# A change to a kernel

A Trainium2 kernel in raw Bass. Each change is traced through the code before it is run; then its result is given, and at the end why.

## The inputs

From the reference program:

~~~python
D_MODEL = 1024
BATCH = 1
SEQ = 256
DEPTH = 2
MIX_WIDTH = D_MODEL
A_HEADS = 8
A_HEAD_DIM = 64
IDX_HEADS = 8
IDX_DIM = 64
TOPK_MAX = 256
Q_BLOCK = 128
B_HEADS = 4
B_KEY_DIM = 64
B_VAL_DIM = 128
GATE_RANK = 16
GATE_TAU = 16.0
CHUNK = 64
D_FF = 2816
N_EXPERTS = 8
TOP_K_EXPERTS = 2
MOE_BLOCK = 256
N_DENSE = (DEPTH + 1) // 2
N_MOE = DEPTH // 2
DN_ALPHA = (2 * DEPTH) ** 0.25
DN_BETA = (8 * DEPTH) ** -0.25
NORM_EPS = 1e-5
A_Q_W = A_HEADS * A_HEAD_DIM
A_K_W = A_HEAD_DIM
A_V_W = A_HEAD_DIM
I_Q_W = IDX_HEADS * IDX_DIM
I_K_W = IDX_DIM
I_W_W = IDX_HEADS
B_Q_W = B_HEADS * B_KEY_DIM
B_K_W = B_HEADS * B_KEY_DIM
B_V_W = B_HEADS * B_VAL_DIM
B_G_W = B_HEADS * B_VAL_DIM
B_A_W = GATE_RANK
SEG_WIDTHS = (A_Q_W, A_K_W, A_V_W, I_Q_W, I_K_W, I_W_W, B_Q_W, B_K_W, B_V_W, B_G_W, B_A_W)
VALUE_SEGS = (2, 8)
PROJ_WIDTH = A_Q_W + A_K_W + A_V_W + I_Q_W + I_K_W + I_W_W + B_Q_W + B_K_W + B_V_W + B_G_W + B_A_W
kernel_name = 'hybrid_dsa_gla_deepnorm_moe'
def setup_inputs(seed: int = 0) -> dict:
    key = jax.random.key(seed)
    ks = jax.random.split(key, 20)
    f32 = jnp.float32
    nrm = lambda k, shape: jax.random.normal(k, shape, f32)
    col_scale = jnp.concatenate([
        jnp.full((w,), DN_BETA if i in VALUE_SEGS else 1.0, f32) for i, w in enumerate(SEG_WIDTHS)])
    return {
        'x': nrm(ks[0], (BATCH, SEQ, D_MODEL)),
        'c': nrm(ks[1], (BATCH, D_MODEL)),
        'w_in': nrm(ks[2], (DEPTH, D_MODEL, PROJ_WIDTH)) * (D_MODEL ** -0.5) * col_scale,
        'w_a2': nrm(ks[3], (DEPTH, GATE_RANK, B_HEADS * B_KEY_DIM)) * (GATE_RANK ** -0.5),
        'b_a': 0.1 * nrm(ks[4], (DEPTH, B_HEADS * B_KEY_DIM)),
        'gla_norm_g': 1.0 + 0.1 * nrm(ks[5], (DEPTH, B_VAL_DIM)),
        'w_out': nrm(ks[6], (DEPTH, MIX_WIDTH, D_MODEL)) * (MIX_WIDTH ** -0.5) * DN_BETA,
        'w_mod': nrm(ks[7], (DEPTH, D_MODEL, 6 * D_MODEL)) * (D_MODEL ** -0.5) * 0.1,
        'b_mod': 0.01 * nrm(ks[8], (DEPTH, 6 * D_MODEL)),
        'ln_g': 1.0 + 0.1 * nrm(ks[9], (DEPTH, 2, D_MODEL)),
        'ln_b': 0.02 * nrm(ks[10], (DEPTH, 2, D_MODEL)),
        'ffn_w_gate': nrm(ks[11], (N_DENSE, D_MODEL, D_FF)) * (D_MODEL ** -0.5),
        'ffn_w_up': nrm(ks[12], (N_DENSE, D_MODEL, D_FF)) * (D_MODEL ** -0.5),
        'ffn_w_down': nrm(ks[13], (N_DENSE, D_FF, D_MODEL)) * (D_FF ** -0.5) * DN_BETA,
        'w_router': nrm(ks[14], (N_MOE, D_MODEL, N_EXPERTS)) * (D_MODEL ** -0.5),
        'b_router': 0.01 * nrm(ks[15], (N_MOE, N_EXPERTS)),
        'moe_w_gate': nrm(ks[16], (N_MOE, N_EXPERTS, D_MODEL, D_FF)) * (D_MODEL ** -0.5),
        'moe_w_up': nrm(ks[17], (N_MOE, N_EXPERTS, D_MODEL, D_FF)) * (D_MODEL ** -0.5),
        'moe_w_down': nrm(ks[18], (N_MOE, N_EXPERTS, D_FF, D_MODEL)) * (D_FF ** -0.5) * DN_BETA,
    }
def setup_inputs(seed=0):
    import zlib
    import numpy as np
    out = dict(_drawn_inputs(seed))
    spreads = {}
    factors = {'b_a': 4.067, 'b_mod': 2.701, 'b_router': 21.744}
    for name, (base, spread) in spreads.items():
        noise = np.random.default_rng([zlib.crc32(name.encode()), seed]).standard_normal(out[name].shape)
        drawn = base * np.exp(spread * noise) if base else spread * noise
        out[name] = __import__('jax').numpy.asarray(drawn.astype(out[name].dtype))
    for name, factor in factors.items():
        out[name] = (out[name] * factor).astype(out[name].dtype)
    return out
~~~

## The kernel

This version passes the check below. Parts that the changes do not touch are left out, as marked.

~~~python
from contextlib import ExitStack
import concourse.bass as bass
from concourse import mybir
F32 = mybir.dt.float32
F32R = mybir.dt.float32r
I32 = mybir.dt.int32
ALU = mybir.AluOpType
ACT = mybir.ActivationFunctionType
AX = mybir.AxisListType
P = 128
D = 1024
KT = D // P
T = 256
TT = T // P
# ... lines 15 to 20 left out
D_FF = 2816
FC = 256
STEPS = D_FF // FC
NE = 8
CHUNK_AT = (0, 1024, 2048)
CHUNK_W = (1024, 1024, 768)
# ... lines 27 to 29 left out
NRAW = 14
GROUPS = 3
SLOTS = GROUPS * 32
PASSES = -(-T // SLOTS)
# ... lines 34 to 39 stand in the diff
ALPHA = (2 * DEPTH) ** 0.25
EPS = 1e-5
NEG = -1.0e30
FILL = -1.0e38
# ... lines 44 to 69 left out
ROW_BUF = (YC + YC + YC + HF + [YC0, X0 + 4, X0 + 2, X0 + 3] + HF + [X0 + i for i in range(8)] + HF
# ... lines 71 to 78 left out
def hybrid_decoder(nc, x, c, w_in, w_a2, b_a, gla_norm_g, w_out, w_mod, b_mod, ln_g, ln_b,
# ... lines 80 to 82 left out
    with ctx:
        top = [16640]
        def place(name, shape, dt=F32, at=None):
            size = 4
            for n in shape[1:]:
                size *= n
            size = (size + 31) // 32 * 32
            if at is None:
                at = top[0]
                top[0] += size
            return nc.alloc_sbuf_tensor_at(name, shape, dt, offset=at)
# ... lines 94 to 96 left out
        hTH_at = top[0]
        hT_H = place("hT_H", [P, KT, T], F32R)
        hTL_at = top[0]
        hT_L = place("hT_L", [P, KT, T], F32R)
        hfull_at = top[0]
        hfull = place("hfull", [P, KT, T])
        ycat_at = top[0]
        ycat = place("ycat", [P, TT, D])
        rows_at = top[0]
# ... lines 106 to 118 left out
        ident = place("ident", [P, P])
        slot_id = place("slot_id", [P, P])
# ... lines 121 to 126 left out
        cols = place("cols", [P, P])
# ... lines 128 to 151 left out
        over = top[0]
# ... lines 153 to 160 left out
        end = top[0]
# ... lines 162 to 196 left out
        at_sb = place("at_sb", [P, 3, 512])
        assert top[0] <= end, (top[0] - end)
# ... lines 199 to 206 stand in the diff
        v2 = place("v2", [P, 6, TT])
# ... lines 208 to 213 stand in the diff
        top[0] = spare_at
        mod_acc = [place(f"mod_acc{i}", [P, D]) for i in range(2)]
# ... lines 216 to 222 left out
        u_raw = [place(f"u_raw{i}", [P, KT, UNITC], at=at) for i, at in enumerate(u_at)]
        u_low = [place(f"u_low{i}", [P, KT, UNITC], F32R, at=at) for i, at in enumerate(u_at)]
        u_high = [place(f"u_high{i}", [P, KT, UNITC], F32R, at=at) for i, at in enumerate(uh_at)]
# ... lines 226 to 249 stand in the diff
        for name in """const c_ld x_ld stage_ld stage2_ld small_ld rows_ld wa2_ld pads stageT cols_rd cact mod_sum ik row_rd mod_ps modT x_ln xT_ps hfull hT_H hT_L
            brow_ld gn_ld wH wL proj evac idx_ps relu idxacc dve_chain act_chain pool_chain z_ps az decay
# ... lines 252 to 259 stand in the diff
        w_ld = [sem(f"s_w_ld{i}") for i in range(4)]
        f_ld = {k: [sem(f"s_f_ld_{k}{i}") for i in range(3)] for k in "gud"}
        m_ld = [sem(f"s_m_ld{i}") for i in range(NRAW)]
# ... lines 263 to 303 left out
        def _(sp):
# ... lines 305 to 385 left out
            mg, mu, md = moe_w_gate[0], moe_w_up[0], moe_w_down[0]
            sp.wait_ge(s["yT_L"], 8)
            def slot_free(pr, n):
                if not isinstance(pr, int) or pr or n >= NRAW - FIRST:
                    sp.wait_ge(s["m_used"], pr * PER_PAIR + FIRST + n - NRAW + 1 + FREE)
            def load_gate_up(e, pr, n, c):
                f = slice(CHUNK_AT[c], CHUNK_AT[c] + CHUNK_W[c])
# ... lines 393 to 401 stand in the diff
                    if a:
                        slot_free(pr, n + a)
                    first = CHUNK_AT[c] + a * 256
                    sp.dma_start(raw_w[i][:].rearrange("p j d -> p (j d)"),
                                 md[e, first:first + 256, :].rearrange("(p j) d -> p (j d)", j=2)).then_inc(m_ld[i], 16)
# ... lines 407 to 422 left out
            sp.wait_ge(s["npass"], 1)
            npass = sp.value_load(npass_i[0:1, 0:1], min_val=1, max_val=PASSES)
            n_last = sp.value_load(npass_i[0:1, 1:2], min_val=LAST1, max_val=LAST2)
# ... lines 426 to 436 left out
        def _(pool):
            n = [0]
            def link(ins):
                n[0] += 1
                ins.then_inc(s["pool_chain"], 1)
                pool.wait_ge(s["pool_chain"], n[0])
# ... lines 443 to 446 left out
            pool.dma_start(br_row[:], b_router[0:1, :].broadcast_to([P, NE])).then_inc(s["small_ld"], 16)
# ... lines 448 to 459 left out
            link(pool.affine_select(out=ahead[:], in_=ahead[:], compare_op=ALU.is_ge, fill=FILL, base=P,
                                    pattern=[[-1, T]], channel_multiplier=1))
            pool.iota(slot_id[:], pattern=[[1, P]], base=0, channel_multiplier=0, allow_small_or_imprecise_dtypes=True)
# ... lines 463 to 468 stand in the diff
            def load_rows(ph):
                l, k = ph // 2, ph % 2
                pool.dma_start(lng_row[:], ln_g[l, k:k + 1, :].broadcast_to([P, D])).then_inc(s["rows_ld"], 16)
                pool.dma_start(lnb_row[:], ln_b[l, k:k + 1, :].broadcast_to([P, D])).then_inc(s["rows_ld"], 16)
            def norm_power(ph):
                for t in range(TT):
                    pool.wait_ge(s["mv"], ph * TT + t + 1)
                    link(pool.tensor_scalar(veps[:, t:t + 1], mv[:, t, 1:2], EPS, None, ALU.add))
                    rows = pool.tensor_tensor(rstd[:, t:t + 1], veps[:, t:t + 1], half_neg[:, 0:1], ALU.pow)
                    if ph < 3:
                        link(rows)
                        rows = pool.tensor_scalar(shift_n[:, t:t + 1], mv[:, t, 0:1], rstd[:, t:t + 1], -1.0, ALU.mult, ALU.mult)
                    rows.then_inc(s["rstd"], 1)
            def gate_bias(l, a, row):
                pool.dma_start(row[:], b_mod[l:l + 1, a * D:(a + 1) * D].broadcast_to([P, D])).then_inc(s["brow_ld"], 16)
            def mixer(l):
                link(pool.memset(wa2[:], 0.0))
                for q in range(4):
                    pool.dma_start(wa2[BLK * q + RANK:BLK * (q + 1), :], w_a2[l]).then_inc(s["wa2_ld"], 16)
                pool.memset(qfP[:], 0.0)
                pool.memset(qxP[:], 0.0).then_inc(s["pads"], 1)
                if l:
                    pool.wait_ge(s["x_ln"], 4)
                load_rows(2 * l)
                pool.dma_start(gnorm[:], gla_norm_g[l:l + 1, :].broadcast_to([P, B_DV])).then_inc(s["gn_ld"], 16)
                for t in range(TT):
                    pool.wait_ge(s["ssq"], l * TT + t + 1)
                    link(pool.tensor_scalar(rms[:, t, :], ssq[:, t, :], 1.0 / B_DV, EPS, ALU.mult, ALU.add))
                    pool.tensor_tensor(rms[:, t, :], rms[:, t, :], half_neg[:, 4:8], ALU.pow).then_inc(s["rms"], 1)
            pool.wait_ge(s["mod_sum"], 2)
            gate_bias(0, 2, g_row)
            mixer(0)
            norm_power(0)
            gate_bias(0, 5, g_row)
            pool.wait_ge(s["x_ln"], 2)
# ... lines 504 to 517 stand in the diff
        def _(act):
            A = nc.scalar.activation
            n = [0]
            def link(ins):
                n[0] += 1
                ins.then_inc(s["act_chain"], 1)
                act.wait_ge(s["act_chain"], n[0])
            act.wait_ge(s["c_ld"], 16)
            A(c_act[:], c_col[:], ACT.Silu).then_inc(s["cact"], 1)
            def conv_unit(l, u):
# ... lines 528 to 530 left out
                elif l:
                    act.wait_ge(s["f_gu"], 2 * (STEPS - 1))
                dst, src = u_high[(u - PLAIN) % 3], u_raw[u % 4]
                if u == U_KEYS:
                    A(dst[:, :, 0:P], src[:, :, 0:P], ACT.Copy).then_inc(s["wH"], 1)
                else:
                    A(dst[:], src[:], ACT.Copy).then_inc(s["wH"], 1)
# ... lines 538 to 693 left out
            for q in range(STEPS):
                if q + 1 < STEPS:
                    dense_conv_gu(q + 1)
                act.wait_ge(s["f_gu"], 2 * q + 1)
# ... lines 698 to 708 left out
                act.wait_ge(s["f_gu"], 2 * q + 2)
# ... lines 710 to 720 left out
            act.wait_ge(s["f_t"], 2 * STEPS)
            hidden_high(1, 7, hidT10_H)
            mixer(1)
            def silu_chunk(pr, par, cc):
                E, w = pr * 2 + par, HALF[cc % 3]
                act.wait_ge(s["m_used"], pr * PER_PAIR + (FIRST + par * PER_EXPERT + GU_AT[cc] + KT if cc else KT) + FREE)
                if not isinstance(E, int) or E or cc:
                    act.wait_ge(s["m_tH"], E * 9 + 3 * cc)
# ... lines 729 to 770 stand in the diff
            n_last = act.value_load(npass_i[0:1, 1:2], min_val=LAST1, max_val=LAST2)
            with act.Fori(0, n_last) as pr:
                act_expert(pr, 0, False, False)
                act_expert(pr, 1, False, False)
            act_expert(n_last, 0, True, False)
            act.wait_ge(s["modT"], 11)
            act_expert(n_last, 1, True, True)
# ... lines 778 to 784 stand in the diff
        def _(pe):
            mm = nc.tensor.matmul
# ... lines 787 to 791 left out
            def transposed_tokens(src, signal):
                for b in range(4):
# ... lines 794 to 798 left out
                    last.then_inc(s[signal], 1)
# ... lines 800 to 832 left out
            def project(l, u, between=None):
                b = bank[4 + u % 2]
                if u < PLAIN:
                    pe.wait_ge(w_ld[u % 4], unit_landed(l, u))
                    if l and u == U_BQ:
                        for t in range(TT):
                            tok = slice(t * P, (t + 1) * P)
# ... lines 840 to 860 left out
                WH, WL, W = u_high[(u - PLAIN) % 3], u_low[u % 4], u_raw[u % 4]
# ... lines 862 to 865 left out
                if u in (U_BV0, U_BV1, U_BG0, U_BG1):
                    for t in range(TT):
                        tok = slice(t * P, (t + 1) * P)
# ... lines 869 to 885 left out
            def project_out(l, i, kts, tiles=range(TT)):
# ... lines 887 to 889 left out
                for t in tiles:
                    tok, o = slice(t * P, (t + 1) * P), bank[4 + 2 * t + v // 2][:, (v % 2) * 256:(v % 2 + 1) * 256]
# ... lines 892 to 1101 left out
            def tokens_back(i):
# ... lines 1103 to 1105 left out
                last.then_inc(s["xb_ps"], 1)
# ... lines 1107 to 1114 left out
            last.then_inc(s["rt_ps"], 1)
            for i in range(1, 4):
                if i == 3:
                    pe.wait_ge(s["lg_rd"], 1)
                tokens_back(i)
            pe.wait_ge(s["sel"], 1)
            sel = rt[8]
            mm4(bank[7][:, 16:24], upper[:], sel[:, 0, :], start=True, stop=True)
            mm4(bank[7][:, 24:32], ones[:, 0:P], sel[:, 0, :], start=True, stop=False)
# ... lines 1124 to 1142 stand in the diff
                cols = W[:, :, 0:CHUNK_W[c]].rearrange("k m (j r) -> k m j r", r=256)
# ... lines 1144 to 1161 stand in the diff
                        for q in range(4):
                            h, b = q // 2, q % 2
# ... lines 1164 to 1176 stand in the diff
                gather(r, 6 if r % 2 == 0 else 4)
            for k in range(KT):
                if k % 2 == 0:
                    pe.wait_ge(s["xg"], k // 2 + 1)
                gate_up_tile(0, k - FIRST, k, 0, 0)
            pe.wait_ge(s["npass"], 1)
            n_last = pe.value_load(npass_i[0:1, 1:2], min_val=LAST1, max_val=LAST2)
            def pe_expert(pr, par, final, ends):
# ... lines 1185 to 1223 stand in the diff
                        pe.wait_ge(s["m_y1"], n_done + g + 1)
                    for h in range(2):
                        half = slice(64 * h, 64 * h + 64)
                        last = mm(bank[(6, 0)[t] + h][:], last_S[half, g, t * P:(t + 1) * P], y_last[half, g, :],
                                  start=(g == 0), stop=(g == GROUPS - 1))
                        if g == GROUPS - 1:
                            last.then_inc(s["m_sc"], 1)
        @block.vector
        def _(dve):
            V = nc.vector
            n = [0]
            def link(ins):
                n[0] += 1
                ins.then_inc(s["dve_chain"], 1)
                dve.wait_ge(s["dve_chain"], n[0])
# ... lines 1239 to 1287 left out
            def norm_and_modulation(ph):
                base = 48 * ((ph + 1) // 2) + 24 * ((ph + 1) % 2)
# ... lines 1290 to 1300 left out
            def condition_rows(rows):
                for n in rows:
                    m, l, a, k = MOD_ROWS[n]
                    row, acc = mod_row[int(n >= ROWS_MIX1)][ROW_BUF[n]], mod_acc[m % 2][:]
# ... lines 1305 to 1556 left out
            dve.wait_ge(s["f_tH"], 2 * STEPS)
            hidden_low(1, 7, hidT10_L, hidT10_H)
            gate_apply(9, (0, 1), g_row)
            def dense_terms(t):
                dve.wait_ge(s["f_d"], 4 * STEPS - (4 if t == 0 else 0))
                for h in range(2):
                    cc = slice(h * 512, (h + 1) * 512)
                    last = V.tensor_tensor(ycat[:, t, cc], bank[(2, 5)[t] + h][:], g_row[:, cc], ALU.mult)
                link(last)
            layer_norm(1, dense_terms)
# ... lines 1567 to 1573 stand in the diff
            rev = rev8[:].unsqueeze(1).broadcast_to([P, TT, NE])
            for t in range(TT):
                last = V.tensor_tensor(lg[:, t, :], bank[(7, 5)[t]][:, 0:NE], br_row[:], ALU.add)
            last.then_inc(s["lg_rd"], 1)
            dve.wait_ge(s["lg_rd"], 1)
            def first_highest(src, value, mark):
                link(V.tensor_reduce(value, src[:], AX.X, ALU.max))
# ... lines 1581 to 1598 stand in the diff
            link(V.tensor_tensor(rank_m[:], rank[:], sel[:], ALU.mult))
            link(V.memset(rank_tab[:], -1.0))
            V.tensor_scalar(rank_tab[:, :, 1:1 + NE], rank_m[:], -1.0, None, ALU.add)
            for p in range(1, PASSES):
# ... lines 1603 to 1621 stand in the diff
                link(V.tensor_tensor(npass_f[:, 1:2], npass_f[:, 1:2], npass_f[:, 2:3], ALU.add))
            link(V.tensor_scalar(npass_f[:, 2:3], npass_f[:, 1:2], NE / 2.0, -1.0, ALU.mult, ALU.add))
            V.tensor_copy(npass_i[:], npass_f[:, 1:3]).then_inc(s["npass"], 1)
            dve.wait_ge(s["expd"], 1)
# ... lines 1626 to 1636 stand in the diff
                def blocks(g):
                    dve.wait_ge(s["m_hid"], E * 9 + 3 * cc + (g + 1))
                    V.transpose(heT[(par + cc) % 2][:, g, 0:w // 32, :].rearrange("s n c -> s (n c)"), he[:, g, 0:w]).then_inc(s["m_tH"], 1)
                for g in range(GROUPS):
                    dve.wait_ge(s["m_silu"], E * 9 + 3 * cc + g + 1)
                    h = he[:, g, 0:w].rearrange("s (j b c) -> s j b c", b=2, c=32)
                    V.tensor_tensor(h, h, bank[g][:, w:2 * w].rearrange("s (j c b) -> s j b c", b=2, c=32), ALU.mult).then_inc(s["m_hid"], 1)
# ... lines 1644 to 1646 left out
            def expert_rows(E):
                for g in range(GROUPS):
                    dve.wait_ge(s["m_y0"], E * GROUPS + (g + 1))
                    for h in range(2):
# ... lines 1651 to 1681 stand in the diff
            n_last = dve.value_load(npass_i[0:1, 1:2], min_val=LAST1, max_val=LAST2)
            with dve.Fori(0, n_last) as pr:
# ... lines 1684 to 1690 stand in the diff
            for t in range(TT):
                last = V.tensor_scalar(last_G[:, t].rearrange("p g (q s) -> p g q s", q=4),
# ... lines 1693 to 1700 stand in the diff
            dve.wait_ge(s["g3"], 2)
            dve.wait_ge(s["m_used"], n_last * PER_PAIR + FIRST + PER_PAIR - KT + FREE)
            for g in range(GROUPS):
# ... lines 1704 to 1710 stand in the diff
                V.bn_aggr(mv[:, t, :], stats[:, t]).then_inc(s["mv"], 1)
# ... lines 1712 to 1717 left out
            for t in range(TT):
                dve.wait_ge(s["rstd"], 3 * TT + t + 1)
                V.scalar_tensor_tensor(out=x_sb[:, t, :], in0=x_sb[:, t, :], scalar=rstd[:, t:t + 1], in1=lnb_row[:],
                                       op0=ALU.mult, op1=ALU.add).then_inc(s["x_ln"], 1)
# ... lines 1722 to 1739 left out
~~~

## The check

Each version is built for the chip and then run in the instruction-level simulator with its race detector on. The run must end, and the outputs must be finite and agree with the reference within bounds. A version can fail by a data race, a semaphore race, a deadlock, NaN or inf, wrong values, a read of memory that it has not written, or a refusal by the build. The simulator fills memory that was never written with NaN and refuses most reads of bytes that still belong to an earlier tile.

## Change 1, to the kernel above

~~~diff
--- before.py
+++ after.py
@@ -34,6 +34,7 @@
 GU_AT, DOWN_AT = (None, 0, 12, 24), (8, 20, 32)
 PER_EXPERT, FIRST = 35, 8
 PER_PAIR = 2 * PER_EXPERT
+ROWS = (PASSES * NE + 1) * SLOTS
 FREE = 8
 LAST1, LAST2 = NE // 2 - 1, PASSES * NE // 2 - 1
 UNITC = 256
@@ -199,8 +200,12 @@
         assert end <= 229344, end
         pT1 = place("pT1", [P, 16, P], at=hfull_at)
         top[0] = end
-        one_G = place("one_G", [P, TT, SLOTS])
-        one_S = place("one_S", [P, T], F32R)
+        zeros = place("zeros", [P, 256])
+        routed = place("routed", [P, 2, TT, NE])
+        row_f = place("row_f", [P, 6, 2, TT])
+        row_to = place("row_to", [P, 2, TT], I32)
+        row_back = place("row_back", [P, 2, TT], I32)
+        gate_back = place("gate_back", [P, 2, TT])
         rank_tab = place("rank_tab", [P, TT, PASSES * NE + 1])
         gate_tab = place("gate_tab", [P, TT, PASSES * NE + 1])
         rt = [place(f"rt{i}", [P, TT, NE]) for i in range(10)]
@@ -208,6 +213,8 @@
         tick = place("tick", [P, 8])
         npass_f = place("npass_f", [P, 4])
         npass_i = place("npass_i", [P, 2], I32)
+        x_slots = nc.dram_tensor("x_slots", [ROWS, D], F32, kind="Internal").ap()
+        y_slots = nc.dram_tensor("y_slots", [ROWS, D], F32, kind="Internal").ap()
         assert top[0] <= 229344, top[0]
         spare_at = top[0]
         mod_first = place("mod_first", [P, KT, 2 * D], at=over)
@@ -226,24 +233,20 @@
         raw_at = [over + 8192 * i for i in (0, 1, 2, 3, 6, 7, 8, 9, -6, -5, -4, -3, -2, -1)]
         assert over + 80 * 1024 <= end
         raw_w = [place(f"raw_w{i}", [P, 2, WMAX], at=raw_at[i]) for i in range(NRAW)]
-        one_P = place("one_P", [P, TT, 2, SLOTS], F32R, at=over + 40 * 1024)
+        one_P = place("one_P", [P, TT, 2, SLOTS], at=over + 40 * 1024)
         heT = [place(f"heT{i}", [P, GROUPS, 8, 32], at=hidT_at + 3072 * i) for i in range(2)]
         he = place("he", [P, GROUPS, 256], at=hidT_at + 8192)
-        xg = place("xg", [P, 2, KT, SLOTS], at=hTH_at)
+        xg = place("xg", [P, 2, GROUPS, KT, 32], at=hTH_at)
         y_sum = place("y_sum", [P, D], at=hTL_at)
-        last_G = place("last_G", [P, TT, GROUPS, P], at=hTL_at)
-        gate3_half = place("gate3_half", [P, 512], at=hTL_at + 4096)
+        x_rows = place("x_rows", [P, GROUPS, 256], at=hTL_at + 4096)
+        last_G = place("last_G", [P, TT, GROUPS, P], at=rows_at)
+        gate3_half = place("gate3_half", [P, 512], at=hfull_at + 6144)
+        back = [[place(f"back{t}_{j}", [P, D], at=over + (32 + 8 * t + 4 * j) * 1024) for j in range(2)] for t in range(TT)]
         last_S = place("last_S", [P, GROUPS, T], at=hTH_at)
         y_last = place("y_last", [P, GROUPS, 512], at=hfull_at)
         score, dsel, prob, relu = [score0, score1], [dsel0, dsel1], [prob0, prob1], [relu_a, relu_b]
-        xH0 = place("xH0", [P, D], F32R, at=rows_at)
-        xH1 = place("xH1", [P, D], F32R, at=over + 32 * 1024)
-        xL0 = place("xL0", [P, D], F32R, at=over + 36 * 1024)
-        xL1 = place("xL1", [P, D], F32R, at=hfull_at + 4096)
-        xH, xL = [xH0, xH1], [xL0, xL1]
+        xb = [place(f"xb{t}", [P, D], at=over + (32 + 4 * t) * 1024) for t in range(TT)]
         XB, XB_ORDER = ((4, 5), (6, 3)), ((0, 0), (1, 0), (1, 1), (0, 1))
-        yH = place("yH", [P, D], F32R, at=hfull_at)
-        yL = place("yL", [P, D], F32R, at=spare_at + 4096)
         gate3_row = mod_acc[0]
         bank = [ctx.enter_context(nc.psum_tensor(f"bank{i}", [P, 512], F32)) for i in range(8)]
         s = {}
@@ -252,8 +255,9 @@
             qe ke kx_e kfac_rd gla_in hfull_a lnm wo at_ps at_sb at_msk o_ps ssq rms lg_ps lg_sb nmax pexp pt_ps pt_sb pv_ps ycat
             yT_ps yT_H yT_L mv rstd x_n g3 stored
             f_guH f_guL f_gu f_silu f_hid f_t f_tH f_tL f_dH f_dL f_d
-            rt_ps lg8 expd sel rank_ps npass lg_rd xb_ps xsplit xsplitL G xg_ps xg
-            m_used m_silu m_hid m_tH m_oS m_st m_S m_sc m_acc m_y0 m_y1 m_yH m_yL m_end""".split():
+            rt_ps lg8 expd sel rank_ps npass lg_rd xb_ps xsplit G xg_ps xg
+            zeroed row_to sent x_rows x_turned y_kept y_all row_back came
+            m_used m_silu m_hid m_tH m_oS m_st m_S m_sc m_acc m_y0 m_y1 m_end""".split():
             s[name] = sem("s_" + name)
         row_ld = [sem(f"s_row_ld{i}") for i in range(NROWBUF)]
         mod_ld = row_ld + [sem(f"s_mod_ld{i}") for i in range(NROWBUF, len(FIRST_ROWS))]
@@ -393,9 +397,8 @@
                 for k in range(KT):
                     i = (FIRST + n + k) % NRAW
                     slot_free(pr, n + k)
-                    rows = slice(k * P, (k + 1) * P)
-                    sp.dma_start(raw_w[i][:, 0, 0:CHUNK_W[c]], mg[e, rows, f]).then_inc(m_ld[i], 16)
-                    sp.dma_start(raw_w[i][:, 1, 0:CHUNK_W[c]], mu[e, rows, f]).then_inc(m_ld[i], 16)
+                    sp.dma_start(raw_w[i][:, 0, 0:CHUNK_W[c]], mg[e, :, f].rearrange("(p b) f -> b p f", b=KT)[k]).then_inc(m_ld[i], 16)
+                    sp.dma_start(raw_w[i][:, 1, 0:CHUNK_W[c]], mu[e, :, f].rearrange("(p b) f -> b p f", b=KT)[k]).then_inc(m_ld[i], 16)
             def load_down(e, pr, n, c):
                 for a in (1, 0, *range(2, TILES[c] // 2)):
                     i = (FIRST + n + a) % NRAW
@@ -463,6 +466,9 @@
             pool.iota(rev8[:], pattern=[[-1, NE]], base=NE, channel_multiplier=0, allow_small_or_imprecise_dtypes=True)
             pool.memset(half_neg[:], -0.5).then_inc(s["const"], 1)
             pool.memset(tick[:, 0:1], 0.0).then_inc(s["m_used"], FREE)
+            pool.memset(tick[:, 1:2], 0.0).then_inc(s["x_turned"], 1)
+            pool.memset(tick[:, 2:3], 0.0).then_inc(s["y_kept"], 16)
+            link(pool.memset(zeros[:], 0.0))
             link(pool.memset(stage2[:], 0.0))
             pool.dma_start(stage2[0:32, :], ln_g.rearrange("l s (j p) -> (l s j) p", p=P)).then_inc(s["stage2_ld"], 16)
             pool.dma_start(stage2[32:64, :], ln_b.rearrange("l s (j p) -> (l s j) p", p=P)).then_inc(s["stage2_ld"], 16)
@@ -504,14 +510,29 @@
             load_rows(1)
             norm_power(1)
             gate_bias(1, 2, g_row)
+            for p in range(PASSES):
+                row = (p * NE + NE) * SLOTS
+                pool.dma_start(x_slots[row:row + SLOTS, :].rearrange("r (a c) -> r a c", a=4),
+                               zeros[0:SLOTS, :].unsqueeze(1).broadcast_to([SLOTS, 4, 256])).then_inc(s["zeroed"], 16)
             mixer(1)
             pool.wait_ge(s["mod_ps"], 10)
             gate_bias(1, 5, gate3_row)
             norm_power(2)
+            pool.wait_ge(s["zeroed"], 16 * PASSES)
+            pool.wait_ge(s["xsplit"], 4)
+            pool.wait_ge(s["row_to"], 1)
+            for j in range(2):
+                for t in range(TT):
+                    pool.indirect_dma_start(x_slots[:, :], bass.IndirectOffsetOnAxis(ap=row_to[:, j, t:t + 1], axis=0), xb[t][:], None)\
+                        .then_inc(s["sent"], 16)
             pool.wait_ge(s["x_ln"], 6)
-            pool.wait_ge(s["xsplitL"], 2)
-            pool.memset(ycat[:], 0.0).then_inc(s["m_acc"], 4)
             pool.wait_ge(s["m_end"], 1)
+            pool.wait_ge(s["row_back"], 1)
+            pool.wait_ge(s["y_all"], 1)
+            for t in range(TT):
+                for j in range(2):
+                    pool.indirect_dma_start(back[t][j][:], None, y_slots[:, :], bass.IndirectOffsetOnAxis(ap=row_back[:, j, t:t + 1], axis=0))\
+                        .then_inc(s["came"], 16)
             load_rows(3)
             norm_power(3)
         @block.scalar
@@ -729,42 +750,45 @@
                 for g in range(GROUPS):
                     A(he[:, g, 0:w].rearrange("s (j b c) -> s j b c", b=2, c=32),
                       bank[g][:, 0:w].rearrange("s (j c b) -> s j b c", b=2, c=32), ACT.Silu).then_inc(s["m_silu"], 1)
-            def gathered(done, r, b=6):
-                act.wait_ge(s["xg_ps"], done + r + 1)
-                A(xg[:, :, 2 * r:2 * r + 2, :], bank[b][:, 0:4 * SLOTS].rearrange("p (k i n) -> p i k n", k=2, i=2), ACT.Copy)\
-                    .then_inc(s["xg"], 1)
+            def gathered(r, b):
+                act.wait_ge(s["xg_ps"], r + 1)
+                A(xg[:, :, :, 2 * r:2 * r + 2, :].rearrange("p i g k n -> p k (i g) n"),
+                  bank[b][:, 0:4 * SLOTS].rearrange("p (k a n) -> p k a n", k=2, n=32), ACT.Copy).then_inc(s["xg"], 1)
             def expert_rows(E, pr, n):
                 act.wait_ge(s["m_used"], pr * PER_PAIR + FIRST + n + FREE)
+                act.wait_ge(s["y_kept"], E * 16 + 16)
                 for g in range(GROUPS):
                     for h in range(2):
                         last = A(y_sum[32 * g:32 * g + 32, h * 512:h * 512 + 512], bank[3 + g][64 * h:64 * h + 32, :], ACT.Copy)
                     last.then_inc(s["m_y0"], 1)
                 act.wait_ge(s["m_y1"], E + 1)
-                for h in range(2):
-                    cc = slice(h * 512, h * 512 + 512)
-                    A(yH[0:SLOTS, cc], y_sum[0:SLOTS, cc], ACT.Copy).then_inc(s["m_yH"], 1)
-            def slots_of_tokens(E):
-                act.wait_ge(s["m_st"], E + 1)
-                A(one_S[0:SLOTS, :], bank[7][0:SLOTS, 0:T], ACT.Copy).then_inc(s["m_S"], 1)
+                act.dma_start(y_slots[bass.ds(E * SLOTS, SLOTS), :], y_sum[0:SLOTS, :]).then_inc(s["y_kept"], 16)
+            def load_tokens(E):
+                act.wait_ge(s["x_turned"], E + 1)
+                rows = x_slots[bass.ds(E * SLOTS + 3 * SLOTS, SLOTS), :].rearrange("(g s) (q c) -> q s g c", g=GROUPS, q=4)
+                for q in range(4):
+                    act.dma_start(x_rows[32 * q:32 * q + 32, :, :], rows[q]).then_inc(s["x_rows"], 16)
             act.wait_ge(s["proj"], 2 * NU)
             normalise(2)
             for i, (t, h) in enumerate(XB_ORDER):
                 act.wait_ge(s["xb_ps"], i + 1)
-                A(xH[t][:, h * 512:(h + 1) * 512], bank[XB[t][h]][:], ACT.Copy).then_inc(s["xsplit"], 1)
+                A(xb[t][:, h * 512:(h + 1) * 512], bank[XB[t][h]][:], ACT.Copy).then_inc(s["xsplit"], 1)
             act.wait_ge(s["lg8"], 1)
             A(v2[:, 3, :], v2[:, 2, :], ACT.Exp).then_inc(s["expd"], 1)
             for r in range(4):
-                gathered(0, r, 6 if r % 2 == 0 else 4)
+                gathered(r, 6 if r % 2 == 0 else 4)
             silu_chunk(0, 0, 0)
+            act.wait_ge(s["sent"], 16 * 2 * TT)
             def act_expert(pr, par, final, ends):
                 E = pr * 2 + par
                 expert_rows(E, pr, par * PER_EXPERT)
-                slots_of_tokens(E)
+                if not final:
+                    load_tokens(E)
                 silu_chunk(pr, par, 1)
+                if ends:
+                    act.wait_ge(s["y_kept"], E * 16 + 32)
+                    A(tick[:, 3:4], tick[:, 0:1], ACT.Copy).then_inc(s["y_all"], 1)
                 silu_chunk(pr, par, 2)
-                if par and not final:
-                    for r in range(4):
-                        gathered(pr * 4 + 4, r)
                 if not ends:
                     silu_chunk(pr, par, 3)
             act.wait_ge(s["npass"], 1)
@@ -778,7 +802,7 @@
             for h in range(2):
                 p = slice(64 * h, 64 * h + 64)
                 A(gate3_half[p, :], gate3_row[p, h * 512:(h + 1) * 512], ACT.Copy).then_inc(s["g3"], 1)
-            act.wait_ge(s["m_st"], n_last * 2 + 3)
+            act.wait_ge(s["m_st"], 1)
             A(last_S[:, 0:2, :], bank[6][:].rearrange("p (g t) -> p g t", g=2), ACT.Copy)
             A(last_S[:, 2, :], bank[7][:, 0:T], ACT.Copy).then_inc(s["m_S"], 1)
         @block.tensor
@@ -1124,19 +1148,12 @@
             mm4(bank[7][:, 24:32], upper[:], sel[:, 1, :], start=False, stop=True)
             mm4(bank[7][:, 32:40], ones[:, 0:P], sel[:, 0, :], start=True, stop=False)
             mm4(bank[7][:, 32:40], ones[:, 0:P], sel[:, 1, :], start=False, stop=True).then_inc(s["rank_ps"], 1)
-            def gather(r, b=6):
+            def gather(r, b):
                 for i in range(2):
-                    kt = 2 * r + i
-                    for j, part in enumerate((xH, xL)):
-                        for t in range(TT):
-                            last = mm(bank[b][:, i * 2 * SLOTS:(i + 1) * 2 * SLOTS], part[t][:, kt * P:(kt + 1) * P],
-                                      one_P[:, t].rearrange("p i n -> p (i n)"), start=(j == 0 and t == 0), stop=(j == 1 and t == TT - 1))
+                    for t in range(TT):
+                        last = mm(bank[b][:, i * 2 * SLOTS:(i + 1) * 2 * SLOTS], xb[t][:].rearrange("p (f b) -> p b f", b=KT)[:, 2 * r + i, :],
+                                  one_P[:, t].rearrange("p i n -> p (i n)"), start=(t == 0), stop=(t == TT - 1))
                 last.then_inc(s["xg_ps"], 1)
-            def scatter(i, b):
-                t, h = i // 2, i % 2
-                tok, cc = slice(t * P, (t + 1) * P), slice(h * 512, (h + 1) * 512)
-                mm(bank[b][:], one_S[0:SLOTS, tok], yH[0:SLOTS, cc], start=True, stop=False)
-                mm(bank[b][:], one_S[0:SLOTS, tok], yL[0:SLOTS, cc], start=False, stop=True).then_inc(s["m_sc"], 1)
             def gate_up_tile(pr, n, k, c, i, ends=False):
                 W = raw_w[(FIRST + n) % NRAW]
                 pe.wait_ge(m_ld[(FIRST + n) % NRAW], slot_landed(pr, n, ends))
@@ -1144,18 +1161,13 @@
                 for g in range(GROUPS):
                     for q in range(4):
                         last = mm(bank[g][32 * q:32 * q + 32, 0:2 * HALF[c]].rearrange("s (m j r) -> s m j r", m=2, r=64),
-                                  xg[:, i, k, 32 * g:32 * g + 32], cols[:, :, :, 64 * q:64 * q + 64], start=(k == 0), stop=(k == KT - 1))
+                                  xg[:, i, g, k, :], cols[:, :, :, 64 * q:64 * q + 64], start=(k == 0), stop=(k == KT - 1))
                 last.then_inc(s["m_used"], 1)
-            def down_pairs(E, pr, par, n, c, pairing, ends):
+            def down_pairs(E, pr, par, n, c, ends):
                 pe.wait_ge(s["m_tH"], E * 9 + 3 * c + 3)
+                if c == 0:
+                    pe.wait_ge(s["m_y1"], E + 1)
                 for a in range(TILES[c] // 2):
-                    if pairing:
-                        if a == 0:
-                            pe.wait_ge(s["m_acc"], E * 4 + 8)
-                            pe.wait_ge(s["G"], pr + 2)
-                        else:
-                            pe.wait_ge(s["xg"], pr * 4 + 4 + a)
-                        gather(a)
                     W = raw_w[(FIRST + n + a) % NRAW]
                     pe.wait_ge(m_ld[(FIRST + n + a) % NRAW], slot_landed(pr, n + a, ends))
                     for g in range(GROUPS):
@@ -1164,13 +1176,8 @@
                             last = mm(bank[3 + g][32 * q:32 * q + 32, :], heT[(par + c) % 2][:, g, 2 * a + b, :], W[:, b, h * 512:(h + 1) * 512],
                                       start=(c == 0 and a == 0), stop=(c == 2 and a == TILES[c] // 2 - 1))
                     last.then_inc(s["m_used"], 1)
-            def slot_transposes(E):
-                pe.wait_ge(s["m_oS"], E + 1)
-                for t in range(TT):
-                    last = nc.tensor.transpose(bank[7][0:SLOTS, t * P:(t + 1) * P], one_G[:, t, :], ident[:])
-                last.then_inc(s["m_st"], 1)
             pe.wait_ge(s["G"], 1)
-            pe.wait_ge(s["xsplitL"], 2)
+            pe.wait_ge(s["xsplit"], 4)
             for r in range(4):
                 if r >= 2:
                     pe.wait_ge(s["xg"], r - 1)
@@ -1185,39 +1192,25 @@
                 E = pr * 2 + par
                 for cc in (1, 2, 3):
                     if cc < 3 or not ends:
-                        if cc == 3 and par:
-                            pe.wait_ge(s["xg"], pr * 4 + 8)
+                        if cc == 3:
+                            pe.wait_ge(s["xg"], E + 4)
                         pe.wait_ge(s["m_hid"], E * 9 + 3 * cc)
                         for k in range(KT):
                             gate_up_tile(pr, par * PER_EXPERT + GU_AT[cc] + k, k, cc % 3, par if cc < 3 else 1 - par, ends)
-                            if cc == 1 and k == 1:
-                                pe.wait_ge(s["m_acc"], E * 4 + 4)
-                                slot_transposes(E)
-                            if cc == 1 and k == 4:
-                                pe.wait_ge(s["m_S"], E + 1)
-                                pe.wait_ge(s["m_yL"], E * 2 + 2)
-                                scatter(0, 6)
-                                scatter(1, 7)
-                            if cc == 2 and k == 2:
-                                pe.wait_ge(s["m_acc"], E * 4 + 6)
-                                scatter(2, 6)
-                                scatter(3, 7)
-                    pairing = cc == 2 and par and not final
                     if cc == 3 and ends:
-                        pe.wait_ge(s["m_acc"], E * 4 + 8)
-                        pe.wait_ge(s["m_oS"], E + 2)
+                        pe.wait_ge(s["m_oS"], 1)
                         for g in range(GROUPS):
                             for t in range(TT):
                                 last = nc.tensor.transpose(bank[6 + g // 2][:, g % 2 * T + t * P:g % 2 * T + (t + 1) * P], last_G[:, t, g, :], ident[:])
                         last.then_inc(s["m_st"], 1)
-                    down_pairs(E, pr, par, par * PER_EXPERT + DOWN_AT[cc - 1] - (KT if cc == 3 and ends else 0), cc - 1, pairing, ends)
+                    down_pairs(E, pr, par, par * PER_EXPERT + DOWN_AT[cc - 1] - (KT if cc == 3 and ends else 0), cc - 1, ends)
             with nc.Fori(0, n_last, engines=[pe.engine], hint_back_edge=True) as pr:
                 pe_expert(pr, 0, False, False)
                 pe_expert(pr, 1, False, False)
             pe_expert(n_last, 0, True, False)
             pe_expert(n_last, 1, True, True)
             n_done = n_last * 2 + 2
-            pe.wait_ge(s["m_S"], n_done + 1)
+            pe.wait_ge(s["m_S"], 1)
             for t in range(TT):
                 for g in range(GROUPS):
                     if t == 0:
@@ -1567,7 +1560,8 @@
             mixer(1)
             dve.wait_ge(s["rt_ps"], 1)
             dve.wait_ge(s["small_ld"], 32)
-            lg, cand, oh1, lg2, oh2, tmp, gate = rt[0], rt[1], rt[2], rt[3], rt[4], rt[5], rt[6]
+            lg, cand, base, lg2, tmp, gate = rt[0], rt[1], rt[2], rt[3], rt[5], rt[6]
+            oh1, oh2 = routed[:, 0], routed[:, 1]
             rank, sel, rank_m = rt[7], rt[8], rt[9]
             def wide(v):
                 return v.unsqueeze(2).broadcast_to([P, TT, NE])
@@ -1581,18 +1575,12 @@
                 link(V.tensor_tensor(cand[:], src[:], wide(value), ALU.is_equal))
                 link(V.tensor_tensor(cand[:], cand[:], rev, ALU.mult))
                 link(V.tensor_reduce(v2[:, 5, :], cand[:], AX.X, ALU.max))
-                link(V.tensor_tensor(mark[:], cand[:], wide(v2[:, 5, :]), ALU.is_equal))
+                link(V.tensor_tensor(mark, cand[:], wide(v2[:, 5, :]), ALU.is_equal))
             first_highest(lg, v2[:, 0, :], oh1)
-            link(V.scalar_tensor_tensor(out=lg2[:], in0=oh1[:], scalar=FILL, in1=lg[:], op0=ALU.mult, op1=ALU.add))
+            link(V.scalar_tensor_tensor(out=lg2[:], in0=oh1, scalar=FILL, in1=lg[:], op0=ALU.mult, op1=ALU.add))
             first_highest(lg2, v2[:, 1, :], oh2)
-            V.tensor_tensor(sel[:], oh1[:], oh2[:], ALU.add).then_inc(s["sel"], 1)
+            V.tensor_tensor(sel[:], oh1, oh2, ALU.add).then_inc(s["sel"], 1)
             V.tensor_tensor(v2[:, 2, :], v2[:, 1, :], v2[:, 0, :], ALU.subtract).then_inc(s["lg8"], 1)
-            def low_x(i):
-                t, h = XB_ORDER[i]
-                cc = slice(h * 512, (h + 1) * 512)
-                dve.wait_ge(s["xsplit"], i + 1)
-                return V.tensor_tensor(xL[t][:, cc], bank[XB[t][h]][:], xH[t][:, cc].bitcast(F32), ALU.subtract)
-            low_x(0)
             dve.wait_ge(s["sel"], 1)
             dve.wait_ge(s["rank_ps"], 1)
             link(V.tensor_scalar(rank[:], bank[7][:, 16:32].rearrange("p (t e) -> p t e", t=2), 1.0, None, ALU.add))
@@ -1603,19 +1591,12 @@
                 last = V.tensor_scalar(rank_tab[:, :, 1 + p * NE:1 + (p + 1) * NE], rank_m[:], -1.0 - p * SLOTS, None, ALU.add)
             link(last)
             link(V.tensor_reduce(npass_f[:, 0:1], bank[7][:, 32:40], AX.X, ALU.max))
-            def one_hot(col, signal):
-                for t in range(TT):
-                    last = V.tensor_scalar(one_G[:, t, :], slot_id[:, 0:SLOTS], rank_tab[:, t, bass.ds(col, 1)], None, ALU.is_equal)
-                last.then_inc(s[signal], 1)
             def pair_one_hot(col):
                 for t in range(TT):
                     for i in range(2):
                         last = V.tensor_scalar(one_P[:, t, i, :], slot_id[:, 0:SLOTS], rank_tab[:, t, bass.ds(col + i, 1)], None, ALU.is_equal)
                 last.then_inc(s["G"], 1)
             pair_one_hot(1)
-            for i in range(1, 4):
-                last = low_x(i)
-            last.then_inc(s["xsplitL"], 2)
             link(V.tensor_scalar(npass_f[:, 1:2], npass_f[:, 0:1], float(SLOTS), 1.0, ALU.is_gt, ALU.add))
             for p in range(2, PASSES):
                 link(V.tensor_scalar(npass_f[:, 2:3], npass_f[:, 0:1], float(p * SLOTS), None, ALU.is_gt))
@@ -1626,11 +1607,34 @@
             link(V.tensor_scalar(v2[:, 4, :], v2[:, 3, :], 1.0, None, ALU.add))
             link(V.reciprocal(v2[:, 0, :], v2[:, 4, :]))
             link(V.tensor_tensor(v2[:, 1, :], v2[:, 3, :], v2[:, 0, :], ALU.mult))
-            V.tensor_tensor(tmp[:], oh1[:], wide(v2[:, 0, :]), ALU.mult)
-            link(V.tensor_tensor(gate[:], oh2[:], wide(v2[:, 1, :]), ALU.mult))
+            V.tensor_tensor(tmp[:], oh1, wide(v2[:, 0, :]), ALU.mult)
+            link(V.tensor_tensor(gate[:], oh2, wide(v2[:, 1, :]), ALU.mult))
             link(V.memset(gate_tab[:], 0.0))
             for p in range(PASSES):
                 last = V.tensor_tensor(gate_tab[:, :, 1 + p * NE:1 + (p + 1) * NE], gate[:], tmp[:], ALU.add)
+            def both(v):
+                return v.unsqueeze(1).broadcast_to([P, 2, TT, NE])
+            at, of, more, other, spare, turn = [row_f[:, i] for i in range(6)]
+            pick = cols[:, 0:4 * NE].rearrange("p (j t e) -> p j t e", j=2, t=TT)
+            link(V.scalar_tensor_tensor(out=base[:], in0=rev, scalar=-float(SLOTS), in1=rank[:], op0=ALU.mult, op1=ALU.add))
+            link(V.tensor_tensor(pick, routed[:], both(base[:]), ALU.mult))
+            link(V.tensor_reduce(at, pick, AX.X, ALU.add))
+            link(V.tensor_tensor(pick, routed[:], both(rank[:]), ALU.mult))
+            link(V.tensor_reduce(of, pick, AX.X, ALU.add))
+            link(V.tensor_scalar(at, at, float(NE * SLOTS + SLOTS - 1), None, ALU.add))
+            for p in range(1, PASSES):
+                link(V.tensor_scalar(more, of, float(p * SLOTS), float(NE * SLOTS - SLOTS), ALU.is_gt, ALU.mult))
+                link(V.tensor_tensor(at, at, more, ALU.add))
+            V.tensor_copy(row_to[:], at).then_inc(s["row_to"], 1)
+            link(V.tensor_scalar(npass_f[:, 3:4], npass_f[:, 1:2], float(NE * SLOTS), None, ALU.mult))
+            link(V.tensor_scalar(other, at, npass_f[:, 3:4], None, ALU.is_ge))
+            link(V.tensor_tensor(turn[:, 0, :], at[:, 1, :], at[:, 0, :], ALU.subtract))
+            link(V.tensor_scalar(turn[:, 1, :], turn[:, 0, :], -1.0, None, ALU.mult))
+            link(V.tensor_tensor(turn, turn, other, ALU.mult))
+            link(V.tensor_tensor(turn, turn, at, ALU.add))
+            V.tensor_copy(row_back[:], turn).then_inc(s["row_back"], 1)
+            link(V.tensor_scalar(spare, other, -1.0, 1.0, ALU.mult, ALU.add))
+            V.tensor_tensor(gate_back[:], v2[:, 0:2, :], spare, ALU.mult)
             norm_out(2)
             def hidden_chunk(pr, par, cc):
                 E, w = pr * 2 + par, HALF[cc % 3]
@@ -1651,31 +1655,28 @@
                         a = y_sum[32 * g:32 * g + 32, h * 512:h * 512 + 512]
                         last = V.tensor_tensor(a, a, bank[3 + g][64 * h + 32:64 * h + 64, :], ALU.add)
                 last.then_inc(s["m_y1"], 1)
-                for h in range(2):
-                    dve.wait_ge(s["m_yH"], E * 2 + (h + 1))
-                    cc = slice(h * 512, (h + 1) * 512)
-                    V.tensor_tensor(yL[0:SLOTS, cc], y_sum[0:SLOTS, cc], yH[0:SLOTS, cc].bitcast(F32), ALU.subtract)\
-                        .then_inc(s["m_yL"], 1)
+            def turn_tokens(E, par):
+                dve.wait_ge(s["x_rows"], E * 64 + 64)
+                for g in range(GROUPS):
+                    last = V.transpose(xg[:, par, g].rearrange("p k n -> p (k n)"), x_rows[:, g, :].rearrange("p (f b) -> p b f", b=KT))
+                last.then_inc(s["x_turned"], 1)
+                dve.wait_ge(s["x_turned"], E + 2)
+                V.memset(tick[:, 4:5], 0.0).then_inc(s["xg"], 1)
             def accumulate(E, quarters, banks):
                 for i, b in zip(quarters, banks):
                     t, h = i // 2, i % 2
                     a = ycat[:, t, h * 512:(h + 1) * 512]
-                    dve.wait_ge(s["m_sc"], E * 4 + (i + 1))
-                    if i == 0:
-                        dve.wait_ge(s["m_acc"], E * 4 + 4)
+                    dve.wait_ge(s["m_sc"], i + 1)
                     V.scalar_tensor_tensor(out=a, in0=bank[b][:], scalar=gate_tab[:, t, bass.ds(E, 1)],
                                            in1=a, op0=ALU.mult, op1=ALU.add).then_inc(s["m_acc"], 1)
             hidden_chunk(0, 0, 0)
             def dve_expert(pr, par, final, ends):
                 E = pr * 2 + par
-                one_hot(E, "m_oS")
                 expert_rows(E)
-                accumulate(E, (0, 1), (6, 7))
                 hidden_chunk(pr, par, 1)
-                accumulate(E, (2, 3), (6, 7))
-                if par and not final:
-                    pair_one_hot(E + 2)
                 hidden_chunk(pr, par, 2)
+                if not final:
+                    turn_tokens(E, par)
                 if not ends:
                     hidden_chunk(pr, par, 3)
             dve.wait_ge(s["npass"], 1)
@@ -1684,7 +1685,6 @@
                 dve_expert(pr, 0, False, False)
                 dve_expert(pr, 1, False, False)
             n_done = n_last * 2 + 2
-            dve.wait_ge(s["xg"], n_done * 2)
             V.memset(tick[:, 6:7], 0.0).then_inc(s["m_end"], 1)
             dve_expert(n_last, 0, True, False)
             dve_expert(n_last, 1, True, True)
@@ -1693,8 +1693,11 @@
                                        slot_id[:, 0:SLOTS].rearrange("p (g s) -> p g s", g=GROUPS).unsqueeze(2).broadcast_to([P, GROUPS, 4, 32]),
                                        rank_tab[:, t, bass.ds(n_done, 1)], None, ALU.is_equal)
             last.then_inc(s["m_oS"], 1)
-            dve.wait_ge(s["m_acc"], n_done * 4 + 4)
+            dve.wait_ge(s["came"], 32 * TT)
             for t in range(TT):
+                link(V.tensor_scalar(ycat[:, t, :], back[t][0][:], gate_back[:, 0, t:t + 1], None, ALU.mult))
+                link(V.scalar_tensor_tensor(out=ycat[:, t, :], in0=back[t][1][:], scalar=gate_back[:, 1, t:t + 1], in1=ycat[:, t, :],
+                                            op0=ALU.mult, op1=ALU.add))
                 link(V.tensor_tensor(ycat[:, t, :], ycat[:, t, :], gate3_row[:], ALU.mult))
                 link(V.scalar_tensor_tensor(out=ycat[:, t, :], in0=x_sb[:, t, :], scalar=ALPHA, in1=ycat[:, t, :],
                                             op0=ALU.mult, op1=ALU.add))
@@ -1704,7 +1707,7 @@
                 V.tensor_tensor(y_last[:, g, :], bank[3 + g][:], gate3_half[:], ALU.mult).then_inc(s["m_y1"], 1)
             for t in range(TT):
                 accumulate(n_done, (2 * t, 2 * t + 1), ((6, 7), (0, 1))[t])
-                dve.wait_ge(s["m_acc"], n_done * 4 + 6 + 2 * t)
+                dve.wait_ge(s["m_acc"], 2 + 2 * t)
                 for h in range(2):
                     last = V.bn_stats(stats[:, t, h, :], ycat[:, t, h * 512:(h + 1) * 512])
                 link(last)
~~~

### Trace

1. Hunks in order.
- `ROWS = (PASSES * NE + 1) * SLOTS`: with T=256 and SLOTS=96, PASSES=3 and ROWS=2400.
- `one_G`, `one_S` go; `zeros`, `routed`, `row_f`, `row_to`, `row_back`, `gate_back` come; DRAM `x_slots`, `y_slots` are added.
- `one_P` becomes F32; `xg` becomes `[P,2,GROUPS,KT,32]`; `x_rows`, `back`, `xb` are placed; `last_G` moves to `rows_at`, `gate3_half` to `hfull_at + 6144`.
- New semaphores: zeroed, row_to, sent, x_rows, x_turned, y_kept, y_all, row_back, came.
- SP: weight rows are taken as d = 8p + k.
- Pool: seeds for `x_turned` and `y_kept`, zero blocks, indirect sends and gathers; the `ycat` memset is removed.
- ACT: `gathered`, `expert_rows` with a store, `load_tokens`.
- PE: gather from `xb`; scatters, in-loop pairing and slot transposes are removed.
- DVE: row arithmetic, `turn_tokens`, final combination from `back`, re-based m_sc/m_acc counts.

2. Space. Removed: `one_G` 768 + `one_S` 1024 = 1792 bytes. Added: 1024 + 128 + 96 + 32 + 32 + 32 = 1344. The region shrinks by 448 bytes, so the limit assert holds.

3. Overlaps. `y_sum` takes hTL 0..4095 and `x_rows` 4096..7167, inside 8192. `y_last` takes hfull 0..6143 and `gate3_half` 6144..8191. `xb` is at over+32K..40K and `one_P` at over+40K; `raw_at` skips indices 4 and 5, exactly that hole. `back` covers over+32K..48K and is written after `y_all`. ACT reaches `y_all` after xg_ps and `act.wait_ge(s["sent"], 16 * 2 * TT)`, so readers of `xb` and `one_P` are finished.

4. Is `last_G` at `rows_at` safe against `load_rows(3)`? Pool issues that load after `y_all`; DVE writes `last_G` after its last expert; no printed wait orders them. Whether `lng_row` begins at `rows_at` is in left-out lines. The old `m_end` after `xg >= n_done * 2` makes an overlap thinkable, but it stays open.

5. Does the contraction order match? The PE gather puts d = 8f + b on partition f for k = b. The weights give partition p the row 8p + k. `x_rows` partition 32q+s holds d = 256q + c; with c = 8f + b, the 32x32 transpose lands it on partition 32q+f, and (32q+f)*8+b = 256q+8f+b. All three agree. In `gathered`, a = (i,g) has 6 values and 2*6*32 = 384 = 4*SLOTS.

6. Row numbers. `rank` is one-based and rev = 8-e. So `at` = rank - 96(8-e) + 768 + 95 = 96(e+1) + rank - 1. Rank 97 adds 672, giving 96(e+1) + 768: pass 1, slot 0. The largest pass-2 block is 24, ending at row 2399, in bounds. `load_tokens(E)` reads block E+3, that is expert E+2. At turn E, y of expert E-1 goes to block E. Both fit.

7. The last expert's block is n_done = 8*npass, starting at 768*npass. `other` marks exactly those rows; `turn` replaces the index by the partner's and `spare` zeroes the gate. The two choices name different experts, so the partner is never in that block. The PE scatter supplies the last expert.

8. Counts. `y_kept` is 16 at E=0; each store adds 16 and the next `expert_rows` needs E*16+16, one store in flight. `x_rows` gains 64 per turn, and `E * 64 + 64` is the full count. `xg` is 4 after the first gathers; cc=3 at E=0 needs 4, at E=1 needs 5, which `turn_tokens(0)` supplies. The last load is at E=2*n_last-1, for expert 2*n_last+1. Final m_sc runs 1..4 and m_acc is awaited at 2, then 4. The counts close without a cycle.

9. PSUM. Banks 3..5 are overwritten by the down projection after `pe.wait_ge(s["m_y1"], E + 1)`, which replaces the removed m_yL chain. Banks 6 and 7 have no in-loop user now. Gathers wait for `xsplit` 4, the last read of the `xb` banks. This is covered.

10. The seed `then_inc(s["y_kept"], 16)` raises a DMA semaphore before its first DMA. The Trainium skill's page "DMA: Bandwidth & Descriptors" says such a semaphore must be 0 at first DMA use. Its arithmetic still adds up here, but it stays a risk. So does the transpose with a 2-D output and a 3-D input, about which the Trainium skill does not say.

11. Who writes every row of `x_slots` before it is read? Pool zeroes only `row = (p * NE + NE) * SLOTS`: blocks 8, 16 and 24. The four sends write one row per token and choice, 512 rows. A pass has 8 blocks of 96, or 768 rows. Expert 0 and 1 tokens in pass 0 also take rows in blocks 1 and 2.

12. Blocks 3..7 (experts 2..6 of pass 0) are loaded whole: `rows = x_slots[bass.ds(E * SLOTS + 3 * SLOTS, SLOTS), :]`. For them to be filled, 480 of 512 choices must fall on five experts, with 96 or more each. With random normal routing that does not occur, and when npass is above 1 the pass-1 blocks hold only an overflow. So at E=0 the load of block 3 very likely reads unwritten rows, which the simulator holds as NaN.

13. Do those NaNs reach an output? The matmul keeps slot rows apart, the transpose moves but does not mix, and `row_back` names only sent rows. The one mixing product, `last_S` times `y_last`, uses the zeroed last block. The final outputs therefore appear shielded. Yet NaN goes through x_rows, xg, PSUM, Silu, he, y_sum and y_slots, and the check names reads of unwritten memory as a failure.

14. Removed blocks. The `ycat` memset is not needed: the first `tensor_scalar` writes all of `ycat[:, t, :]`. The in-loop one-hots had only the removed scatters and gathers as readers.

15. Weighing. The slot arithmetic and semaphores close. The fault met first, near-certain for this routing, is the load of unwritten `x_slots` rows and the NaN it carries through the expert. The `rows_at` overlap is only possible and comes later. The forecast is a stop on NaN on the way; a pass remains possible if only final outputs are tested.

Verdict before the run: it produces NaN or inf (chance of passing: 40 in 100).

### Result

The version produced NaN or inf.

~~~text
NonfiniteError: x_slots has 4608 nan elements, 18.75%
~~~

## Trying a fix

Steps 11 and 12 found it: 24576 elements make one quarter load, and 4608 are 18 of its 96 slot rows, neither sent nor zeroed. Every loadable block, 3 to 24, needs zeros before the sends. In case the `rows_at` overlap that step 4 left open exists, a Pool wait on `m_st` would close it.

~~~diff
--- before.py
+++ after.py
@@ -511,6 +511,6 @@
             norm_power(1)
             gate_bias(1, 2, g_row)
-            for p in range(PASSES):
-                row = (p * NE + NE) * SLOTS
+            for e in range(3, PASSES * NE + 1):
+                row = e * SLOTS
                 pool.dma_start(x_slots[row:row + SLOTS, :].rearrange("r (a c) -> r a c", a=4),
                                zeros[0:SLOTS, :].unsqueeze(1).broadcast_to([SLOTS, 4, 256])).then_inc(s["zeroed"], 16)
@@ -519,5 +519,5 @@
             gate_bias(1, 5, gate3_row)
             norm_power(2)
-            pool.wait_ge(s["zeroed"], 16 * PASSES)
+            pool.wait_ge(s["zeroed"], 16 * (PASSES * NE - 2))
             pool.wait_ge(s["xsplit"], 4)
             pool.wait_ge(s["row_to"], 1)
@@ -534,4 +534,5 @@
                     pool.indirect_dma_start(back[t][j][:], None, y_slots[:, :], bass.IndirectOffsetOnAxis(ap=row_back[:, j, t:t + 1], axis=0))\
                         .then_inc(s["came"], 16)
+            pool.wait_ge(s["m_st"], 1)
             load_rows(3)
             norm_power(3)
~~~

Blocks 3 to 24 are zeroed by 22 DMAs, and the wait for 352 puts them all before the sends, so no load meets an unwritten row. The `m_st` wait follows the gathers, and the transposes need nothing from `load_rows(3)`, so it closes no cycle. Hidden faults may remain: unwritten later blocks of `y_slots` if a gather is checked over its whole source, or a race on the reused areas. A pass is somewhat more likely. Chance of passing: 62 in 100.

The patched version passed the check.

The run confirms that clearing blocks 3 to 24 before the sends cures the fault; a chip was not tried. It does not show that the `m_st` wait is needed. The `rows_at` overlap was guessed from left-out lines, and neither hunk was run alone. If the areas overlap, that wait keeps the load off `last_G` until the transposes have read it; if they do not, it adds an order that nothing needs. The change's design stays whole.

## Why change 1 failed

The check's rule decides: memory that was never written holds NaN, and a load is tested over all that it reads. Before the change no slot row could lack a value. The matmul in `gather` wrote every column of its output from `one_P`, with zero where no token had the slot.

By the code, a chip would not be harmed by this fault. Slots stay separate rows, `row_back` names only sent rows, and the last expert's block was already cleared.

The trace in hindsight. The forecast before the change was right, and steps 11 and 12 decided it.

Step 13, "goes through x_rows, xg, PSUM, Silu": the run was stopped on `x_slots` itself, at the source of the load.

Step 14, "had only the removed scatters and gathers as readers": `one_G` was read by `slot_transposes`, also removed.

The doubt in step 15, whether only final outputs are tested, is settled: the check flags the unwritten source. The `y_kept` seed of step 10 stands in the patched version, whose pass does not settle it for a chip. Step 4 stays open: the patched version orders the load after the transposes, so its pass does not show whether the areas overlap.

To carry over. When a change moves routed rows through a DRAM scratch tensor in fixed-size blocks, compare the rows loaded per block with the rows sent plus those cleared; a partly filled block is a read of unwritten memory even if no output uses those rows.
